# A change to a kernel

A Trainium2 kernel in raw Bass. Each change is traced through the code before it is run; then its result is given, and at the end why.

## The inputs

From the reference program:

~~~python
D_MODEL = 2048
BATCH = 1
SEQ = 256
DEPTH = 1
F32 = jnp.float32
MIX_WIDTH = D_MODEL
N_MIXERS = 4
GROUP_WIDTH = MIX_WIDTH // N_MIXERS
SWA_HEADS = 8
SWA_KV_HEADS = 2
SWA_HEAD_DIM = GROUP_WIDTH // SWA_HEADS
WINDOW = 128
SWA_BLOCK = 128
CONV_CH = GROUP_WIDTH
CONV_WIDTH = 31
MLA_HEADS = 4
MLA_Q_LORA = 512
MLA_KV_LORA = 256
MLA_NOPE = 128
MLA_ROPE = 64
MLA_V = GROUP_WIDTH // MLA_HEADS
MLA_QBLK = 128
ROPE_THETA = 10000.0
SSM_CH = GROUP_WIDTH
SSM_GROUP_IN = 16
SSM_GROUPS = SSM_CH // SSM_GROUP_IN
SSM_STATE = 64
DT_MIN = 0.001
DT_MAX = 0.1
REL_BUCKETS = 32
REL_MAX_DIST = 128
MEM_TOKENS = 256
XA_HEADS = 4
XA_HEAD_DIM = 128
N_EXPERT_GROUPS = 4
EXPERTS_PER_GROUP = 8
N_EXPERTS = N_EXPERT_GROUPS * EXPERTS_PER_GROUP
EXPERT_TOPK = 2
EXPERT_FF = 512
EXPERT_BLOCK = 256
NORM_EPS = 1e-6
NEG_INF = -1e30
IN_WIDTH = sum(IN_SPLITS)
kernel_name = 'hybrid_parallel_heads_hmoe_trunk'
~~~

The reference program's inputs, by name, type and shape:

~~~text
x: float32 [1, 256, 2048]
mem: float32 [1, 256, 2048]
rel_bias: float32 [32, 8]
ln_mix_g: float32 [1, 2048]
w_in: float32 [1, 2048, 3136]
swa_qn_g: float32 [1, 64]
swa_kn_g: float32 [1, 64]
swa_sinks: float32 [1, 8]
conv_dw_w: float32 [1, 31, 512]
conv_dw_b: float32 [1, 512]
conv_ln_g: float32 [1, 512]
conv_ln_b: float32 [1, 512]
conv_pw_w: float32 [1, 512, 512]
conv_pw_b: float32 [1, 512]
mla_qa_g: float32 [1, 512]
mla_kva_g: float32 [1, 256]
mla_wq_b: float32 [1, 512, 768]
mla_wkv_b: float32 [1, 256, 1024]
mla_qn_nope_g: float32 [1, 128]
mla_qn_rope_g: float32 [1, 64]
mla_kn_nope_g: float32 [1, 128]
mla_kn_rope_g: float32 [1, 64]
ssm_a_re: float32 [1, 32, 64]
ssm_a_im: float32 [1, 32, 64]
ssm_log_dt: float32 [1, 32]
ssm_b_re: float32 [1, 32, 64, 16]
ssm_b_im: float32 [1, 32, 64, 16]
ssm_c_re: float32 [1, 32, 16, 64]
ssm_c_im: float32 [1, 32, 16, 64]
ssm_d: float32 [1, 512]
ssm_glu_w: float32 [1, 512, 512]
ssm_glu_b: float32 [1, 512]
mix_out_g: float32 [1, 2048]
w_out: float32 [1, 2048, 2048]
ln_cross_g: float32 [1, 2048]
mem_ln_g: float32 [1, 2048]
xa_wq: float32 [1, 2048, 512]
xa_wk: float32 [1, 2048, 512]
xa_wv: float32 [1, 2048, 512]
xa_qn_g: float32 [1, 128]
xa_kn_g: float32 [1, 128]
xa_wo: float32 [1, 512, 2048]
ln_moe_g: float32 [1, 2048]
moe_w_group: float32 [1, 2048, 4]
moe_b_group: float32 [1, 4]
moe_w_expert: float32 [1, 2048, 32]
moe_b_expert: float32 [1, 32]
moe_w_gate: float32 [1, 32, 2048, 512]
moe_w_up: float32 [1, 32, 2048, 512]
moe_w_down: float32 [1, 32, 512, 2048]
~~~

## The kernel

This version passes the check below. Parts that the changes do not touch are left out, as marked.

~~~python
from contextlib import ExitStack
import numpy as np
import concourse.bass as bass
from concourse import mybir
F32 = mybir.dt.float32
F32R = mybir.dt.float32r
I32 = mybir.dt.int32
U32 = mybir.dt.uint32
ALU = mybir.AluOpType
ACT = mybir.ActivationFunctionType
AX = mybir.AxisListType
P = 128
T = 256
TT = T // P
D = 2048
KD = D // P
GW = 512
GC = GW // P
# ... lines 19 to 159 left out
TAPS = CONV_W * GC
SEMS = [
    "psum_filled", "psum_drained", "act_order", "dve_order", "x_in2", "x_in3",
    "ident_in", "const_in", "front_const_in", "bias_in", "x_in0", "x_in1", "params_in", "state_in", "ssm_in", "gain_in", "rows_in", "mem_in", "mem1_in",
# ... lines 164 to 172 left out
def trunk(nc, inp, const_d, bucket_d, out):
    ctx = ExitStack()
    with ctx:
        def sb(name, shape, dt=F32, stack=ctx):
            return stack.enter_context(nc.sbuf_tensor(name, shape, dt))
# ... lines 178 to 203 left out
        GB = sb("gain_rows", [P, D], stack=front)
        UT = sb("uT", [P, GC, T], stack=front)
        ZP = sb("z_padded", [P, GC, T + CONV_W - 1], stack=front)
# ... lines 207 to 211 left out
        SQT = sb("sqT", [P, GC, T], stack=front)
# ... lines 213 to 245 left out
        MG = GB[:, 0:KD]
# ... lines 247 to 261 left out
        SQG = CL[:, :, :, :].rearrange("p a b c -> p (a b c)").rearrange("p (k t) -> p k t", k=GC)
        SQ2 = KNT
        CV = KNT[:, :, :]
        SQ3 = XN[:, 0:1024].rearrange("p (k t) -> p k t", k=GC)
        SUM3, SUM1, SUM0 = XN[:, 1024:1280], XN[:, 1280:1536], XN[:, 0:256]
        SQ0 = XN[:, 1024:2048].rearrange("p (k t) -> p k t", k=GC)
# ... lines 268 to 275 left out
        VX = GB[:, 0:1024].rearrange("p (m n) -> p m n", m=2)
        KX = GB[:, 1024:2048].rearrange("p (m n) -> p m n", m=2)
        KXT = UT
# ... lines 279 to 291 left out
        HID = sb("hidden", [P, GC, SLOTS])
# ... lines 293 to 308 left out
        turned = turn_bank[:, 0:256].rearrange("p (k c) -> p k c", k=GC)
# ... lines 310 to 333 left out
        in_w = inp["w_in"][0].rearrange("(p k) n -> p k n", k=KD)
        def piece_source(key):
# ... lines 336 to 339 left out
            if g in ("xv", "xk", "xq"):
                w = inp[{"xv": "xa_wv", "xk": "xa_wk", "xq": "xa_wq"}[g]][0]
                return w.rearrange("(p k) n -> p k n", k=KD)[:, 4 * q:4 * q + 4, :], 4, 512
            if g in ("glu", "pw"):
                w = inp[{"glu": "ssm_glu_w", "pw": "conv_pw_w"}[g]][0]
                return w.rearrange("(k p) n -> p k n", p=P), 4, 512
            if g == "wqb":
                w = inp["mla_wq_b"][0].rearrange("(p k) n -> p k n", k=4)
                return w[:, :, 384 * q:384 * q + 384], 4, 384
            if g == "wkvb":
                return inp["mla_wkv_b"][0].rearrange("(p k) n -> p k n", k=2), 2, 1024
            if g == "co":
                w = inp["xa_wo"][0].rearrange("(k p) n -> p k n", p=P)
                return w[:, :, 512 * q:512 * q + 512], 4, 512
            n = int(g[2:])
            w = inp["w_out"][0].rearrange("(k p) n -> p k n", p=P)
# ... lines 356 to 360 left out
        def moe_source(e, q):
            if q < 4:
                w = inp["moe_w_up" if q % 2 else "moe_w_gate"][0].rearrange("e (p k) n -> p e k n", k=KD)
                return w[:, e, 8 * (q // 2):8 * (q // 2) + 8, :]
            w = inp["moe_w_down"][0].rearrange("e (p h k) n -> p e h k n", h=2, k=2)
            return w[:, e, q - 4, :, :]
        def whole_source(e, q):
            w = inp[("moe_w_gate", "moe_w_up", "moe_w_down")[q]][0]
# ... lines 369 to 389 left out
        def _(sp):
# ... lines 391 to 403 left out
            def whole(e, q, d, arrived):
                sp.dma_start(moe_double(d).rearrange("p (k n) -> p k n", k=KD if q < 2 else GC),
                             whole_source(e, q)).then_inc(arrived[d], 16)
            def token_tile(tt):
                for h in range(2):
                    sp.dma_start(X[:, tt, 1024 * h:1024 * h + 1024],
                                 inp["x"][0, P * tt:P * tt + P, 1024 * h:1024 * h + 1024]).then_inc(s[f"x_in{2 * tt + h}"], 16)
            token_tile(0)
            for i, key in enumerate(PIECES):
# ... lines 413 to 429 left out
                if key == ("u", 3):
                    sp.dma_start(KF[:, :], const_d[:, N_KEPT:N_CONST]).then_inc(s["front_const_in"], 16)
                    for c, name in enumerate(("ssm_b_re", "ssm_b_im")):
                        sp_load(b_raw[:, c, :].rearrange("p (j i) -> p j i", i=16),
                             inp[name][0].rearrange("(j g) n i -> (g n) j i", g=2), "ssm_in")
                    for c, name in enumerate(("ssm_c_re", "ssm_c_im")):
                        sp_load(c_raw[:, c, 0:256].rearrange("p (j n) -> p j n", j=4),
                             inp[name][0].rearrange("(j g) o n -> (g o) j n", g=8), "ssm_in")
                    sp.dma_start(K[:, N_FIRST:N_KEPT], const_d[:, N_FIRST:N_KEPT]).then_inc(s["const_in"], 16)
                    sp.wait_ge(s["mean_sq"], 2)
                    sp.dma_start(XN[:, :], inp["mem"][0, 0:P, :]).then_inc(s["mem_in"], 16)
                    sp.dma_start(MG, inp["mem_ln_g"][0].rearrange("(p k) -> p k", k=KD)).then_inc(s["mem_gain_in"], 16)
                if key == ("cq", 0):
                    wait_filled(sp, "ssmC1")
                    sp.dma_start(XNO, inp["mem"][0, P:T, :]).then_inc(s["mem1_in"], 16)
# ... lines 445 to 453 left out
                if key == ("wo1", PAIRS[0][1]):
                    wait_filled(sp, "mo1")
                    sp.dma_start(GB2, inp["ln_cross_g"].to_broadcast([P, D])).then_inc(s["cross_gain_in"], 16)
                if key == ("co", 1):
                    wait_filled(sp, "wo3d")
                    for a, b, name in ((0, 4, "moe_w_group"), (4, 36, "moe_w_expert")):
                        sp.dma_start(WR[:, :, a:b], inp[name][0].rearrange("(k p) n -> p k n", p=P)).then_inc(
# ... lines 461 to 478 left out
                if h == 0:
                    sp.wait_ge(s["quarter_done"], 1)
                else:
                    sp.wait_ge(head["pieces_done"], 2)
                for k in (4 * h, 8 + 4 * h):
                    a = FF * k
                    sp.dma_start(moe_double(DOUBLES[0])[:, a:a + PIECE].rearrange("p (k n) -> p k n", k=4),
                                 whole_source(STREAM, 0)[:, k:k + 4, :]).then_inc(head_in[DOUBLES[0]], 16)
            sp.wait_ge(head["pieces_done"], 4)
            whole(STREAM, 1, DOUBLES[1], head_in)
            sp.wait_ge(head["pieces_done"], 5)
            expert(LONE, LONE_AT)
            for n in range(2, HEAD_LOADS):
                if n < 5:
                    sp.wait_ge(head["pieces_done"], (8, 10, 12)[n - 2])
                else:
                    sp.wait_ge(head["pieces_done"], freed(n - 5, STREAM))
                whole(STREAM + n // 3, n % 3, DOUBLES[n % 5], head_in)
            def main_load(n):
                whole(MAIN + 1 + n // 3, n % 3, MAIN_DOUBLES[n % 5], main_in)
            sp.wait_ge(head["pieces_done"], freed(HEAD_LOADS - 5, STREAM))
            main_load(0)
            sp.wait_ge(s["tables"], 1)
            n_reg = sp.value_load(n_blk[0:1, 0:1], min_val=2, max_val=TABLE)
            with sp.Fori(1, n_reg) as i:
                e = sp.value_load(blk_e[0:1, bass.ds(i, 1)], min_val=0, max_val=N_EXP - 1)
                for q in range(3):
                    sp.wait_ge(head["pieces_done"], tally(i, PPE, 4 if q < 2 else PPE))
                    d = LOOP_DOUBLES[q]
                    sp.dma_start(moe_double(d).rearrange("p (e k n) -> p e k n", e=1, k=KD if q < 2 else GC),
                                 whole_source(bass.ds(e, 1), q)).then_inc(head_in[d], 16)
            main_load(1)
            for n in range(2, MAIN_LOADS - 3):
                sp.wait_ge(main["pieces_done"], freed(n - 2, 0) if n < 5 else freed(n - 5, 1))
                main_load(n)
            sp.wait_ge(main["pieces_done"], freed(MAIN_LOADS - 7, 1))
            g, u, d = (MAIN_DOUBLES[(MAIN_LOADS - 3 + q) % 5] for q in range(3))
            for q, a in ((0, g), (1, u)):
                sp.dma_start(moe_slot(2 * a).rearrange("p (k n) -> p k n", k=8),
                             whole_source(N_EXP - 1, q)[:, 0:8, :]).then_inc(main_in[a], 16)
            for q, a in ((0, g), (1, u)):
                for h in range(2):
                    k = 8 + 4 * h
                    sp.dma_start(moe_slot(2 * a + 1)[:, PIECE * h:PIECE * h + PIECE].rearrange("p (k n) -> p k n", k=4),
                                 whole_source(N_EXP - 1, q)[:, k:k + 4, :]).then_inc(s["tail_high" if h else "tail_low"], 16)
            sp.wait_ge(main["pieces_done"], freed(MAIN_LOADS - 6, 1))
            w = inp["moe_w_down"][0].rearrange("e (h p k) n -> p e h k n", h=2, k=2)[:, N_EXP - 1, :, :, :]
            for h in range(2):
                sp.dma_start(moe_slot(2 * d)[:, PIECE * h:PIECE * h + PIECE].rearrange("p (k n) -> p k n", k=2),
                             w[:, h, :, 0:1024]).then_inc(main_in[d], 16)
            for c in range(2):
                for h in range(2):
                    a = PIECE * c + 1024 * h
                    sp.dma_start(moe_slot(2 * d + 1)[:, a:a + 1024].rearrange("p (k n) -> p k n", k=2),
                                 w[:, h, :, 1024 + 512 * c:1536 + 512 * c]).then_inc(s[("tail_quarter", "tail_down")[c]], 16)
            stores = (("last_added", 2, 0, 512), ("last_added", 4, 512, 512), ("last_copied", 1, 1024, 256),
                      ("last_copied", 2, 1280, 256), ("last_added", 5, 1536, 256), ("last_copied", 3, 1792, 256))
            for name, n, a, w in stores:
                sp.wait_ge(s[name], n)
                sp.dma_start(out[0].rearrange("(t p) n -> p t n", p=P)[:, :, a:a + w],
                             Y[:, :, a:a + w]).then_inc(s["stored"], 16)
            sp.wait_ge(s["stored"], 16 * len(stores))
        @block.gpsimd
        def _(pool):
            def load(dst, src, sem):
                pool.dma_start(dst, src).then_inc(s[sem], 16)
            load(VR[0:TAPS, 0:P], inp["conv_dw_w"][0].rearrange("w (k p) -> (w k) p", p=P), "params_in")
            for name, n in ROW_SIZE[:12]:
                load(VR[ROW[name]:ROW[name] + n, P:2 * P], inp[name][0].rearrange("(k p) -> k p", p=P), "params_in")
            for name in ("swa_qn_g", "swa_kn_g"):
                for i in range(2):
                    load(VR[ROW[name]:ROW[name] + 1, P + 64 * i:P + 64 * i + 64], inp[name], "params_in")
            load(VR[0:N_BUCKET, 256:264], inp["rel_bias"], "bias_in")
            load(VR[0:N_BUCKET + 1, 264:264 + BIAS_W], bucket_d, "bias_in")
            pool.wait_ge(slot_in[PIECE_NO["u", 3]], 16)
            o = 0
            for name, n in (("swa_sinks", 8), ("mla_qn_rope_g", 64), ("mla_kn_rope_g", 64), ("moe_b_group", 4),
                            ("moe_b_expert", 32)):
                load(BC[:, o:o + n], inp[name].to_broadcast([P, n]), "rows_in")
                o += n
# ... lines 559 to 564 stand in the diff
            def fill(name, cols=512, parts=P):
                assert TASKS[task[0]] == name, (name, TASKS[task[0]])
                if task[0] >= 8:
                    pe.wait_ge(s["psum_drained"], task[0] - 7)
                task[0] += 1
                return bank[(task[0] - 1) % 8][0:parts, 0:cols]
            def filled(mm):
                mm.then_inc(s["psum_filled"], 1)
            def arrived(key):
                i = PIECE_NO[key]
                pe.wait_ge(slot_in[i % FRONT_RING], 16 * (i // FRONT_RING + 1))
            def transposes(name, ins, parts=P, cols=P):
                b = fill(name, cols=len(ins) * cols, parts=parts)
                for i, a in enumerate(ins):
                    mm = pe.transpose(b[:, cols * i:cols * i + cols], a, ident[0:a.shape[0], 0:a.shape[0]])
                filled(mm)
            def model_transposes(prefix, tt, src):
                v = src.rearrange("p (f k) -> p k f", k=KD)
                for q in range(4):
                    transposes(f"{prefix}{tt}{q}", [v[:, 4 * q + i, :] for i in range(4)])
            def token_major(name, pieces, lhs, tt, n, cols, at=0):
                b = fill(name, cols=cols)
                chunks = [(key, c) for key in pieces for c in range(piece_source(key)[1])]
                for i, (key, c) in enumerate(chunks):
                    if c == 0:
                        arrived(key)
                    mm = pe.matmul(b, lhs(i)[:, P * tt:P * tt + P], piece_view(key)[:, c, at:at + cols],
                                   start=i == 0, stop=i == n - 1)
                    if name == "sq1" and i == 7:
                        mm.then_inc(s["half_used"], 1)
                filled(mm)
            def feature_major(name, pieces, rhs, first, n):
                b = fill(name)
                chunks = [(key, c) for key in pieces for c in range(4)]
                for f in range(2):
                    a = P * (first + f)
                    for i, (key, c) in enumerate(chunks):
                        if c == 0:
                            arrived(key)
                        mm = pe.matmul(b[:, T * f:T * f + T], piece_view(key)[:, c, a:a + P], rhs(i),
                                       start=i == 0, stop=i == n - 1)
                        if name == "za1" and f == 1 and i == 7:
                            mm.then_inc(s["half_used"], 1)
                filled(mm)
            def feature_turn(name, src, tt):
                wait_task(pe, f"{name}{tt}")
                transposes(f"{name}T{tt}", [src[:, tt, P * f:P * f + P] for f in range(GC)])
            def hT(i):
                return HT[:, i, :]
            def b_products(js):
                for j in js:
                    q, jj = j % 4, j // 4
                    b = fill(f"bu{j}")
                    for c in range(2):
                        mm = pe.matmul(b[:, T * c:T * c + T], BL[32 * q:32 * q + 32, c, jj, :],
                                       UT[32 * q:32 * q + 32, jj, :], start=True, stop=True)
                    filled(mm)
            def c_products(half):
                b = fill(f"y{half}")
                for f in range(2):
                    pe.wait_ge(s["scan_done"], 4 * half + 2 * f + 2)
                    for q in range(4):
                        for c in range(2):
                            mm = pe.matmul(b[32 * q:32 * q + 32, T * f:T * f + T],
                                           CL[:, c, 2 * half + f, 32 * q:32 * q + 32], XS[:, c, 4 * f + q],
                                           start=c == 0, stop=c == 1)
                filled(mm)
            pe.wait_ge(s["ident_in"], 16)
            for _ in range(4):
                pe.matmul(bank[7][:, 0:P], ident, ident, start=True, stop=True)
            def raw_turned(tt):
                for h in range(2):
                    pe.wait_ge(s[f"x_in{2 * tt + h}"], 16)
                model_transposes("xT", tt, X[:, tt, :])
            def state_input(tt, q):
                b = bank[TASK_NO[f"u{tt}"] % 8][:, 0:512]
                arrived(("u", q))
                wait_task(pe, f"xT{tt}{q}")
                for c in range(4):
                    mm = pe.matmul(b, hT(4 * q + c)[:, P * tt:P * tt + P], piece_view(("u", q))[:, c, :],
# ... lines 645 to 669 left out
            pe.wait_ge(s["params_in"], 16 * 17)
# ... lines 671 to 709 left out
            def glu(i):
                feature_major(f"glu{i}", [("glu", 0)], lambda k: OT[:, 12 + k, :], 2 * i, GC)
# ... lines 712 to 726 left out
            def column_sums(name, src):
                b = fill(name, cols=T)
                for k in range(GC):
                    mm = pe.matmul(b, const("ones"), src[:, k, :], start=k == 0, stop=k == GC - 1)
# ... lines 731 to 784 left out
            for i in range(2):
                feature_major(f"pw{i}", [("pw", 0)], lambda k: ZT[:, k, :], 2 * i, GC)
# ... lines 787 to 803 left out
            for tt in range(TT):
                transposes(f"sqT{tt}", [SQ[:, tt, P * k:P * k + P] for k in range(GC)])
# ... lines 806 to 1087 left out
            def turn_hidden(f, b):
                pe.wait_ge(f["at_out"], tally(b, 1, 1))
                pe.wait_ge(f["gu_out"], tally(b, 1, 1))
                for k in range(GC):
                    ff = GUS[:, :].rearrange("p (f t) -> p t f", t=GC)[:, k, :]
# ... lines 1093 to 1293 left out
        def _(act):
# ... lines 1295 to 1297 left out
            act.dma_start(GM[:, :], inp["ln_mix_g"][0].rearrange("(p k) -> p k", k=KD)).then_inc(s["gain_in"], 16)
            for r, name in enumerate(("ssm_a_re", "ssm_a_im")):
                act.dma_start(SR[:, r, :], inp[name][0].rearrange("(j g) n -> j (g n)", g=2)).then_inc(s["state_in"], 16)
            act.dma_start(SM[0:SSM_TILES, 0:2], inp["ssm_log_dt"][0].rearrange("(j g) -> j g", g=2)).then_inc(
# ... lines 1302 to 1333 left out
                for q in range(4):
                    drain(f"{prefix}{tt}{q}", HT[:, 4 * q:4 * q + 4, P * tt:P * tt + P], four(4))
            def exps(scores, n, w, base, sem):
                for i in range(n):
                    ins = nc.scalar.activation(scores[:, w * i:w * i + w], scores[:, w * i:w * i + w], ACT.Exp,
                                               bias=SM[:, 224 + base + i:225 + base + i],
                                               accum_out=SM[:, 240 + base + i:241 + base + i])
                    st.link(ins, sem if i == n - 1 else None)
            for tt in range(TT):
                if tt == 0:
                    act.wait_ge(s["ident_in"], 16)
                    st.link(nc.scalar.activation(SM[:, 276:277], const("eps"), ACT.Sqrt))
                for h in range(2):
                    act.wait_ge(s[f"x_in{2 * tt + h}"], 16)
                    half = slice(1024 * h, 1024 * h + 1024)
                    mean_square(X[:, tt, half], xn_of[tt][:, half], (144 if h == 0 else 274) + tt, "mean_sq")
                act.wait_ge(s["mean_part"], tt + 1)
                st.link(nc.scalar.activation(SM[:, 272 + tt:273 + tt], SM[:, 274 + tt:275 + tt], ACT.Sqrt, scale=1.0,
                                             bias=SM[:, 277 + tt:278 + tt]), "root")
            assert TASKS[8] == "u0"
            task[0] = 8
            act.wait_ge(s["state_in"], 16 * 3)
            st.link(nc.scalar.activation(SM[0:SSM_TILES, 2:4], SM[0:SSM_TILES, 0:2], ACT.Exp), "step_size")
            act.wait_ge(s["lam_in"], 1)
            st.link(nc.scalar.activation(SR[:, 4, :], SR[:, 2, :], ACT.Exp))
            st.link(nc.scalar.activation(SR[:, 6, :], SR[:, 3, :], ACT.Sin))
            st.link(nc.scalar.activation(SR[:, 7, :], SR[:, 3, :], ACT.Sin, scale=0.5), "lam_out")
            act.wait_ge(s["x_rows_of"], 2)
            drain("u0", URB[:, 0, :], scale=ROWS[:, 0:1])
            drain("ssmP", SM[:, 16:96], cols=80)
            drain("u1", URB[:, 1, :], scale=ROWS[:, 1:2])
            for c in range(2):
                drain(f"uT{c}", UT[:, :, P * c:P * c + P], four(4))
                drain(f"ssmB{c}", BL[:, c, :, :], four(4))
            for c in range(2):
                drain(f"ssmC{c}", CL[:, c, :, :], four(4), scale=1.0 if c == 0 else -1.0)
            drain("params", PR[:, :], cols=TAPS + NROW)
            drain("bias", DSB, cols=BIAS_W, parts=SWA_H)
            def drain_states(js):
                for j in js:
                    drain(f"bu{j}", XS[:, :, j % HALF], lambda b: b.rearrange("p (c n k) -> p c n k", c=2, k=CHUNK))
            drain_states(range(HALF))
            act.wait_ge(s["psum_drained"], TASK_NO["bias"] + 1)
            act.dma_start(dist_d, DSB).then_inc(s["dist_out"], 16)
            def skip(*names):
                for name in names:
                    assert TASKS[task[0]] == name, (name, TASKS[task[0]])
                    task[0] += 1
            drain("rows", ROW_B, cols=T)
            act.wait_ge(s["mem_in"], 16)
            memory_square(0)
            skip("za0", "za1", "zg0")
            wait_turn(act, f"bu{HALF}")
            wait_filled(act, "y0")
            drain_states(range(HALF, HALF + 4))
            drain("y0", OT[:, 12:14, :], four(2))
            drain_states(range(HALF + 4, SSM_TILES))
            act.wait_ge(s["mem1_in"], 16)
            memory_square(1)
            skip("zg1")
            wait_task(act, "zg1")
            st.link(nc.scalar.activation(ZG, ZG, ACT.Tanh, scale=0.5), "gate_out")
            for tt in range(TT):
                drain(f"cq{tt}", CQ[:, tt, :], scale=ROWS[:, tt:tt + 1])
            for tt in range(TT):
                drain(f"ckv{tt}", CKV[:, tt, :], cols=320, scale=ROWS[:, tt:tt + 1])
            act.wait_ge(s["psum_drained"], TASK_NO["bias"] + 1)
            for tt in range(TT):
                drain(f"sq{tt}", SQ[:, tt, :], scale=ROWS[:, tt:tt + 1])
            act.wait_ge(s["dist_out"], 16)
            for tt in range(TT):
                drain(f"skv{tt}", SKV[:, tt, :], cols=256, scale=ROWS[:, tt:tt + 1])
            def drain_memory(tt):
                for q in range(4):
                    drain_parts(f"mT{tt}{q}", [(HT[:, 4 * q + k, P * tt:P * tt + P], lambda b, k=k: b[:, P * k:P * k + P],
                                                dict(func=ACT.Copy, scale=MG[:, 4 * q + k:4 * q + k + 1]))
                                               for k in range(4)])
            act.wait_ge(s["mem_gain_in"], 16)
            drain_memory(0)
            drain("y1", OT[:, 14:16, :], four(2))
            drain_memory(1)
            act.wait_ge(s["mem_rows_of"], 1)
            wait_task(act, "mT13")
            def root_mean_square(name, dst):
                drain(name, dst, cols=T, func=ACT.Sqrt, scale=1.0 / GW, bias=const("eps"))
            drain("xv0", VX[:, 0, :], scale=MROWS[:, 0:1])
            drain("cm", RG[:, 0, :], cols=T, scale=1.0 / GW)
            def drain_glu(i):
                drain_parts(f"glu{i}", [(UT[:, 2 * i + f, :], lambda b, f=f: b[:, T * f:T * f + T],
                                         dict(func=ACT.Tanh, scale=0.5, bias=SM[:, 153 + 2 * i + f:154 + 2 * i + f]))
                                        for f in range(2)])
            act.wait_ge(s["rows_in"], 16 * 8)
            for tt in range(TT):
                drain_parts(f"cqT{tt}", [(CQT[:, k, P * tt:P * tt + P], lambda b, k=k: b[:, P * k:P * k + P],
                                          dict(func=ACT.Copy, scale=GL[:, k:k + 1])) for k in range(4)])
            drain_parts("ckvT", [(CKVT[:, k, :], lambda b, k=k: b[:, T * k:T * k + T],
                                  dict(func=ACT.Copy, scale=GL[:, 4 + k:5 + k])) for k in range(2)])
            act.wait_ge(s["gelu_in"], 1)
            st.link(nc.scalar.activation(L0[:, 0:1024], L0[:, 0:1024], ACT.Tanh, scale=0.7978845608028654), "gelu_th")
            drain("xv1", VX[:, 1, :], scale=MROWS[:, 1:2])
            root_mean_square("cv", RG[:, 1, :])
            for g in range(2):
                for tt in range(TT):
                    drain(f"mq{tt}{g}", MQ[:, tt, 384 * g:384 * g + 384], cols=384)
            act.wait_ge(s["conv_y"], 1)
            st.link(nc.scalar.activation(SQG, ZT, ACT.Tanh, scale=0.5), "conv_th")
            drain_glu(0)
            drain_glu(1)
            for i in range(2):
                drain_parts(f"pw{i}", [(OT[:, 4 + 2 * i + f, :], lambda b, f=f: b[:, T * f:T * f + T],
                                        dict(func=ACT.Identity, scale=1.0, bias=col("conv_pw_b", 2 * i + f)))
                                       for f in range(2)])
            for tt in range(TT):
                for g in range(2):
                    drain(f"mkv{tt}{g}", MKV[:, tt, 512 * g:512 * g + 512])
            root_mean_square("gs3", RG2[:, 3, :])
            drain("xk0", KX[:, 0, :], scale=MROWS[:, 0:1])
            root_mean_square("gs1", RG2[:, 1, :])
            for tt in range(TT):
                drain(f"qnT{tt}", QNT[:, :, P * tt:P * tt + P], four(4), scale=col("mla_qn_nope_g"))
            for tt in range(TT):
                drain(f"qrT{tt}", QRT[:, :, P * tt:P * tt + P], four(2), cols=256)
            for tt in range(TT):
                drain(f"knT{tt}", KNT[:, :, P * tt:P * tt + P], four(4), scale=col("mla_kn_nope_g"))
            drain("krT", KRT[:, :], cols=T)
            def backwards(b):
                return four(4)(b)[:, :, ::-1]
            for tt in range(TT):
                drain(f"sqT{tt}", SQT[:, :, P * tt:P * tt + P], backwards, scale=SM[:, 152:153])
            drain("skT", SKT[:, :, :].rearrange("p v (t q) -> p t v q", t=TT),
                  lambda b: b.rearrange("p (t v q) -> p t v q", t=TT, v=SWA_KV), scale=col("swa_kn_g"))
            act.wait_ge(s["ml_max"], 1)
            exps(L0[:, 0:512], 4, P, 0, "ml_exp")
            act.wait_ge(s["ml_max"], 2)
            exps(L0[:, 512:1536], 4, T, 4, "ml_exp")
            skip("ml00", "ml01", "ml10", "ml11")
            drain("xk1", KX[:, 1, :], scale=MROWS[:, 1:2])
            for n, scores in enumerate((SL0, SL1)):
                act.wait_ge(s["sink_in"], n + 1)
                st.link(nc.scalar.activation(SM[:, 256 + 8 * n:264 + 8 * n], SM[:, 256 + 8 * n:264 + 8 * n], ACT.Exp))
                exps(scores, 8, P * (n + 1), 8 * n, "sl_exp")
                if n == 0:
                    skip("sl00", "sl01", "sl10", "sl12", "sl11", "sl13")
                    wait_turn(act, "mp0")
                    drain("mp0", PT[:, 0:512])
                    drain("mp10", PT[:, 512:1024])
                    drain("mp11", PT[:, 1024:1536])
            skip("wq0", "wq1")
            st.link(nc.scalar.activation(SM[:, 276:277], const("eps"), ACT.Sqrt))
            wait_turn(act, "mo0")
            drain("mo0", OT[:, 8:12, 0:P], four(4))
            drain("mo1", OT[:, 8:12, P:T], four(4))
            for i in range(2):
                drain(f"sp0{i}", four(4)(PT0[:, 512 * i:512 * i + 512]), backwards)
            for i in range(4):
                drain(f"sp1{i}", four(4)(PT1[:, 512 * i:512 * i + 512]), backwards)
            root_mean_square("gs2", RG2[:, 2, :])
            drain("so0", OT[:, 0:4, 0:P], four(4))
            drain("so1", OT[:, 0:4, P:T], four(4))
            root_mean_square("gs0", RG2[:, 0, :])
            assert TASKS[task[0]] == "wo00"
            task[0] += 2 * 4 + 2 * len(SEVEN)
            wait_task(act, "wo2d")
            mean_square(X[:, 0, 0:1536], xn_of[0][:, 0:1536], 148, None)
            mean_square(X[:, 1, 0:1536], xn_of[0][:, 0:1536], 149, None)
            act.wait_ge(s["row0_mixed"], 1)
# ... lines 1500 to 1648 left out
        def _(dve):
# ... lines 1650 to 1856 left out
            for w in range(CONV_W):
                for c in range(GC):
                    z, tap = ZP[:, c, w:w + T], PR[:, GC * w + c:GC * w + c + 1]
                    if w == 0:
                        ins = v.tensor_scalar(acc[:, c, :], z, tap, col("conv_dw_b", c), ALU.mult, ALU.add)
                    else:
                        dve.wait_ge(s["conv_part"], GC * (w - 1) + c + 1)
                        ins = v.scalar_tensor_tensor(acc[:, c, :], z, tap, acc[:, c, :], ALU.mult, ALU.add)
                    ins.then_inc(s["conv_part"], 1)
            dve.wait_ge(s["conv_part"], GC * CONV_W)
# ... lines 1867 to 1892 left out
            for k in range(GC):
                link(v.scalar_tensor_tensor(yo[:, k, :], UT[:, k, :], col("ssm_d", k), yo[:, k, :], ALU.mult, ALU.add))
            g1 = L0[:, 0:1024].rearrange("p (k t) -> p k t", k=GC)
# ... lines 1896 to 1898 left out
            dve.wait_ge(s["rows_in"], 16 * 8)
# ... lines 1900 to 1926 left out
            link(v.tensor_tensor(acc, acc, bc(RG[:, 0, :].unsqueeze(1), [P, GC, T]), ALU.subtract))
# ... lines 1928 to 1931 left out
            link(v.tensor_tensor(acc, acc, bc(RG[:, 1, :].unsqueeze(1), [P, GC, T]), ALU.mult))
            for k in range(GC):
                link(v.tensor_scalar(ZT[:, k, :], acc[:, k, :], col("conv_ln_g", k), col("conv_ln_b", k), ALU.mult,
                                     ALU.add), "conv_y" if k == GC - 1 else None)
# ... lines 1936 to 1943 left out
            def group_scale(g):
# ... lines 1945 to 1947 left out
                for k in range(GC):
                    link(v.scalar_tensor_tensor(o[:, k, :], o[:, k, :], col("mix_out_g", 4 * g + k), RG2[:, g, :],
                                                ALU.mult, ALU.mult), "og_n" if k == GC - 1 else None)
# ... lines 1951 to 1969 left out
            link(v.tensor_scalar(UT[:, :, :], UT[:, :, :], 0.5, 0.5, ALU.mult, ALU.add))
            link(v.tensor_tensor(yo, yo, UT[:, :, :], ALU.mult))
# ... lines 1972 to 2031 left out
                v.tensor_tensor(x, x, bank[TASK_NO[name] % 8][:, :], ALU.add).then_inc(s["psum_drained"], 1)
# ... lines 2033 to 2095 left out
                v.tensor_tensor(halves(x1), halves(x1), twice(b[:, T:2 * T]), ALU.add).then_inc(s["psum_drained"], 1)
# ... lines 2097 to 2101 left out
                v.tensor_tensor(x0, x0, b[:, :], ALU.add).then_inc(s["psum_drained"], 1)
# ... lines 2103 to 2106 left out
                v.tensor_tensor(x, x, c[:, 0:T], ALU.add).then_inc(s["psum_drained"], 1)
# ... lines 2108 to 2116 left out
                v.tensor_tensor(x, x, b[:, T:2 * T], ALU.add).then_inc(s["psum_drained"], 1)
# ... lines 2118 to 2173 left out
            dve.wait_ge(s["rows_in"], 16 * 8)
# ... lines 2175 to 2386 left out
_INS = ['x', 'mem', 'rel_bias', 'ln_mix_g', 'w_in', 'swa_qn_g', 'swa_kn_g', 'swa_sinks', 'conv_dw_w', 'conv_dw_b',
# ... lines 2388 to 2409 left out
~~~

## The check

Each version is built for the chip and then run in the instruction-level simulator with its race detector on. The run must end, and the outputs must be finite and agree with the reference within bounds. A version can fail by a data race, a semaphore race, a deadlock, NaN or inf, wrong values, a read of memory that it has not written, or a refusal by the build. The simulator fills memory that was never written with NaN and refuses most reads of bytes that still belong to an earlier tile.

## Change 1, to the kernel above

~~~diff
--- before.py
+++ after.py
@@ -559,6 +559,14 @@
             load(GL[:, 0:4], inp["mla_qa_g"][0].rearrange("(p k) -> p k", k=4), "rows_in")
             load(GL[:, 4:6], inp["mla_kva_g"][0].rearrange("(p k) -> p k", k=2), "rows_in")
             load(GK[:, :], inp["ln_moe_g"][0].rearrange("(p k) -> p k", k=KD), "rows_in")
+            pool.wait_ge(s["rows_in"], 128)
+            pool.dma_start(GB[:, 1024:2048], inp["mem"][0, 0:P, 0:1024]).then_inc(s["rows_in"], 16)
+            pool.wait_ge(s["rows_in"], 144)
+            pool.dma_start(GB[:, 1024:2048], inp["mem"][0, 0:P, 0:1024], accum_op=ALU.add).then_inc(s["rows_in"], 16)
+            pool.wait_ge(s["rows_in"], 160)
+            pool.wait_ge(s["params_in"], 16 * 17)
+            pool.dma_start(UT[:, :, :], GB[:, 1024:2048].rearrange("p (k t) -> p k t", k=GC), accum_op=ALU.add).then_inc(s["params_in"], 16)
+            pool.wait_ge(s["params_in"], 16 * 18)
         @block.tensor
         def _(pe):
             task = [0]
~~~

### Trace

1. The diff has one hunk, appended to the `block.gpsimd` stream after the eighth `rows_in` load.
   - A wait for `rows_in` 128, then a plain DMA of `mem[0, 0:P, 0:1024]` into `GB[:, 1024:2048]`, with `rows_in` +16.
   - A wait for 144, then the same transfer with `accum_op=ALU.add`, +16, and a wait for 160.
   - A wait for `params_in` 272, an accumulating DMA from that half of `GB` into `UT[:, :, :]`, `params_in` +16, and a wait for 288.
   - No pool tag, PSUM bank or allocation changes.

2. Shapes and legality. `UT` is [128, 4, 256], 1024 elements per partition. The source `p (k t)` with k=4 is also 4 by 256. `sb` defaults to `F32` and neither tensor overrides it, so no cast appears. The Trainium skill's DMA page allows accumulation during DMA only on the GpSimd path, which is the path used. Both operands are SBUF or DRAM, never PSUM. The legality question closes here.

3. Do the counts reach the waits? `rows_in` gets five loads from the named tuple (swa_sinks, two rope gains, two MoE biases), then `GL` twice and `GK` once: 8 loads, 128. The two new DMAs give 144 and 160. `params_in` gets 1 load for the taps, 12 from `ROW_SIZE[:12]`, and 2 by 2 for the swa gains: 17, so 272, matching `pe.wait_ge(s["params_in"], 16 * 17)`. The last new DMA gives 288. No new wait is out of reach.

4. Can an added increment satisfy an older wait early? The Activation and Vector streams wait for `rows_in` at `16 * 8`. The first new increment is issued only after the pool has passed 128, so it cannot stand in for one of the eight loads. The new `params_in` increment likewise follows the 272 wait. Each new DMA is alone in flight on its semaphore. No semaphore race appears in the printed lines.

5. Are the pool DMAs ordered among themselves? The second transfer into `GB` follows the 144 wait, and the third reads `GB` after the 160 wait. A full increment means the data has landed, so the chain is sound internally. The first write is plain, so the first accumulate reads initialised bytes of `GB`. Its result is twice `mem`.

6. Who else touches `UT`? The Activation stream writes it: `drain(f"uT{c}", UT[:, :, P * c:P * c + P], four(4))` for c = 0 and 1. The PE reads it in `b_products`, as `UT[32 * q:32 * q + 32, jj, :]`. The Vector stream reads it with `col("ssm_d", k)`, `drain_glu` rewrites it, and `KXT = UT` reuses it.

   Does anything place the pool's read-modify-write relative to the `uT` drains? Before it, the pool waits only for `slot_in[PIECE_NO["u", 3]]` at 16, `rows_in` and `params_in`. The first says that a weight piece has arrived, not that u was multiplied, turned and drained. The other two count the pool's own loads. No pool wait names `psum_drained` or any Activation progress.

7. Is the opposite order closed, with the drain waiting for the pool? The Activation lines before `drain("uT0")` wait, among others, for `state_in`, `lam_in`, `x_rows_of` and the drained tasks. None asks for `params_in` 288. The PE's printed wait on that semaphore is 272, which the original 17 loads meet, so it does not include the new DMA. The body of `drain` is left out, but the printed threshold for `params_in` is still 272, and nothing printed outside the pool's own stream asks for 288. The DMA and the two drains of `UT` are therefore unordered in both directions.

8. What would each schedule do? If the DMA runs before the drains, its accumulate reads `UT` before the first write, a read of unwritten memory. If it lands between the drains and `b_products`, u is changed by twice `mem`, giving wrong values. The cited page also warns that an accumulate holds nothing between its read and its write, so another write landing in between is lost. All of these follow from the same missing order.

9. `GB[:, 1024:2048]` is also `KX`. `drain("xk0", KX[:, 0, :], ...)` and `drain("xk1", ...)` write it. The Activation stream waited for `rows_in` 128, not 160, so the new transfers are unordered with these writes as well, though far apart in time. Earlier users of this half of `GB` may be in omitted lines. This second conflict is weaker than the one on `UT`.

10. Ranking: the conflict on `UT` between the pool's accumulating DMA and the Activation `uT` drains, with PE reads beside it, exists on every schedule because no semaphore joins them. The unwritten read and the altered values depend on timing. Deadlock and refusal found no support. The forecast is that the race detector reports unordered accesses to `UT`, with an uninitialised read as the nearest alternative.

Verdict before the run: it fails with a data race (chance of passing: 3 in 100).

### Result

The version failed with a data race.

~~~text
RaceCondition: Single-core race (core 0)
READ(uT) without proper synchronization with prior op WRITE(uT) which is Activation instruction #20, but this READ is only synchronized with Activation instructions through #0. The current op is SDMA packets on SWDGE queue 0 (qPoolDynamic) engines 0,1,2,3,4,5,6,7,8,9,10,11,12,13,14,15 (#29 on engine 0).
Prior Instruction I-5346 : ACT Activation wait:S[psum_filled]>=12 out=[dt.float32@uT_set:[[1024, 128], [256, 4], [1, 128]]] in=[dt.float32@bank3_set:[[512, 128], [1, 512]], 0, 1, 0] func=ActivationFunctionType.Copy  update:S[psum_drained]++1
Current Instruction I-513 :  PL DMACopy wait:S[params_in]>=272 out=[dt.float32@uT_set:[[1024, 128], [1, 1024]]] in=[dt.float32@gain_rows_set+1024:[[2048, 128], [1, 1024]]] queue=qPoolDynamic mode=Copy oob_is_err=True cce_op=AluOpType.add single_packet=False ant_dge_precooked=False  update:S[params_in]+=16
~~~

## Trying a fix

Steps 6 and 7 found it: the DMA waiting only for `params_in` 272 reads `uT`, which Activation #20 writes after `psum_filled` 12. The repair must fit a dead interval: after `conv_y`, past the `ssm_d` reads, and before `drain_glu(0)`, which must wait for 288.

~~~diff
--- before.py
+++ after.py
@@ -566,4 +566,5 @@
             pool.wait_ge(s["rows_in"], 160)
             pool.wait_ge(s["params_in"], 16 * 17)
+            pool.wait_ge(s["conv_y"], 1)
             pool.dma_start(UT[:, :, :], GB[:, 1024:2048].rearrange("p (k t) -> p k t", k=GC), accum_op=ALU.add).then_inc(s["params_in"], 16)
             pool.wait_ge(s["params_in"], 16 * 18)
@@ -1446,4 +1447,5 @@
             act.wait_ge(s["conv_y"], 1)
             st.link(nc.scalar.activation(SQG, ZT, ACT.Tanh, scale=0.5), "conv_th")
+            act.wait_ge(s["params_in"], 16 * 18)
             drain_glu(0)
             drain_glu(1)
~~~

`conv_y` follows the `ssm_d` reads and, likely through the scan and output drains, every PE read of u. The accumulate then finds initialised bytes, and `drain_glu` overwrites its result after 288. That Activation wait also precedes both `KX` drains. `conv_y` should not depend on this transfer, so no cycle appears. The remaining risks are an omitted user of `UT` or the upper half of `GB`, and the left-out body of `link`. These leave passing likely. Chance of passing: 84 in 100.

The patched version passed the check.

The run confirms that the `uT` race is gone and that values stay within bounds; the patched version was not run on a chip. The patch cures the fault and keeps all three transfers. It gives up the last one's overlap with the early work, and `drain_glu` overwrites its sum unused. Waiting for `gelu_in` instead of `conv_y` is likely another place, though its increment is left out. The try's path through `link` and the scan rested partly on left-out lines and was marked so. Neither hunk was tested alone.

## Why change 1 failed

An accumulating DMA reads its destination as well as writing it, so it needs order after the earlier writes and reads of those bytes and before the later ones. The Trainium skill's DMA page gives the read-modify-write rule. Before the change the printed pool stream did not touch `UT`, so no wait of the pool had to carry Activation progress.

A chip can be harmed. The failing code lets the DMA add twice `mem` to u after the drain, and another write that lands between the accumulate's read and its write is lost. A DMA finished before both `uT` drains is harmless, since they overwrite it (not run).

The trace in hindsight. The forecast was right. Steps 6 and 7 decided it, and both hold. The message settles the pair for `uT0`; it does not name `uT1` or the PE reads. Step 9's second conflict, on `KX`, is not in the message and was not run alone; in the patched version the Activation wait for 288 stands before both `xk` drains and orders them too. Step 7 leaned on the omitted body of `drain` but marked it. Step 8's unwritten read and altered values were not observed.

To carry over. When an accumulating DMA is added on a buffer that another engine fills, treat it as a read and a write of the destination, and look for a wait that carries that engine's progress, and for one that holds the buffer's next reader or writer until the DMA is done. Counts raised by the issuing queue's own loads do not carry another engine's progress unless those loads were themselves issued after a wait for it.
